# A change to a kernel

A Trainium2 kernel in raw Bass. Each change is traced through the code before it is run; then its result is given, and at the end why.

## The inputs

From the reference program:

~~~python
D_MODEL = 2048
BATCH = 1
SEQ = 256
DEPTH = 1
N_Q_HEADS = 16
N_KV_HEADS = 4
Q_GROUP = N_Q_HEADS // N_KV_HEADS
HEAD_DIM = 128
WINDOW = 128
BLOCK = 128
ATTN_WIDTH = N_Q_HEADS * HEAD_DIM
KV_WIDTH = N_KV_HEADS * HEAD_DIM
SSM_WIDTH = D_MODEL // 2
SSM_GROUP = 16
SSM_GROUPS = SSM_WIDTH // SSM_GROUP
SSM_STATE = 64
DT_MIN = 1e-3
DT_MAX = 1e-1
PEER_HEADS = 8
N_KEYS = 128
N_EXPERTS = N_KEYS * N_KEYS
PEER_QDIM = 256
PEER_HALF = PEER_QDIM // 2
PEER_TOPK = 16
PEER_TOKEN_BLOCK = 128
RMS_EPS = 1e-6
IN_WIDTH = ATTN_WIDTH + 2 * KV_WIDTH + SSM_WIDTH + 2 * D_MODEL
IN_SPLITS = (ATTN_WIDTH, ATTN_WIDTH + KV_WIDTH, ATTN_WIDTH + 2 * KV_WIDTH,
             ATTN_WIDTH + 2 * KV_WIDTH + SSM_WIDTH,
             ATTN_WIDTH + 2 * KV_WIDTH + SSM_WIDTH + D_MODEL)
DEPTH_2 = 2
GRID_W = 64
CTX_LEN = 256
Q_BLOCK = 128
ROPE_THETA = 10000.0
EPS = 1e-6
ALPHA = (2 * DEPTH_2) ** 0.25
BETA = (8 * DEPTH_2) ** -0.25
N_EVEN = (DEPTH_2 + 1) // 2
N_ODD = DEPTH_2 // 2
def setup_inputs(seed=0):
    out = dict(first_inputs(seed))
    for name, value in second_inputs(seed + 1).items():
        if name != "x":
            out[name + "_2"] = value
    return out
def setup_inputs(seed=0):
    import zlib
    import numpy as np
    out = dict(_drawn_inputs(seed))
    spreads = {}
    factors = {'mix_norm_g': 4.524,
     'q_norm_g': 8.0,
     'k_norm_g': 8.0,
     'attn_sink': 5.251,
     'ssm_a_re': 8.0,
     'ssm_b_re': 3.213,
     'ssm_b_im': 3.174,
     'ssm_c_re': 3.206,
     'ssm_c_im': 3.2,
     'ffn_norm_g': 3.051,
     'ctx_2': 8.0,
     'c_ctx_2': 4.546,
     'b_mod_2': 8.0,
     'a_q_norm_2': 8.0,
     'a_w_qb_2': 8.0,
     'a_kv_norm_2': 8.0,
     'a_w_kvb_2': 4.862,
     'c_w_in_2': 3.08,
     'c_q_norm_2': 8.0,
     'c_k_norm_2': 8.0,
     'c_w_out_2': 2.977}
    for name, (base, spread) in spreads.items():
        noise = np.random.default_rng([zlib.crc32(name.encode()), seed]).standard_normal(out[name].shape)
        drawn = base * np.exp(spread * noise) if base else spread * noise
        out[name] = __import__('jax').numpy.asarray(drawn.astype(out[name].dtype))
    for name, factor in factors.items():
        out[name] = (out[name] * factor).astype(out[name].dtype)
    return out
~~~

## The kernel

This version passes the check below. Parts that the changes do not touch are left out, as marked.

~~~python
from contextlib import ExitStack
import concourse.bass as bass
from concourse import mybir
import numpy as np
F32 = mybir.dt.float32
F32R = mybir.dt.float32r
U32 = mybir.dt.uint32
ALU = mybir.AluOpType
ACT = mybir.ActivationFunctionType
AX = mybir.AxisListType.X
P = 128
T = 256
D = 2048
KC = D // P
RING = 4
BLK = 16
# ... lines 17 to 37 left out
G0, N0, A0 = {}, {}, {}
# ... lines 39 to 41 left out
    G0[_name], N0[_name], A0[_name] = _g, _n, _a
# ... lines 43 to 58 left out
NVEC = (_v + 7) // 8 * 8
CONST = {}
# ... lines 61 to 63 left out
    CONST[_name] = (_v, _c)
    _v += _c
NCONST = _v
def at(c, i, s):
    return c if i is None or s == 0 else i * s + c
class Tile:
    def __init__(self, phase, j, i=None, per=0, dper=None, acc=1, skip=0):
        self.i, self.gs = i, per
        self.ns = per if dper is None else dper
        g0 = G0[phase] + j + skip
        self.slot, self.g0 = g0 % RING, g0
        pat = MIXED.get(phase, [True])
        jd = sum(pat[t % len(pat)] for t in range(j + skip))
        self.n0 = N0[phase] + jd
        self.par = self.n0 % 2
        self.a0 = A0[phase] + (4 * jd if phase.startswith("mla") else jd)
    def loaded(self):
        return at(16 * (self.g0 // RING + 1), self.i, 16 * self.gs // RING)
    def done(self):
        return at(self.g0 + 1, self.i, self.gs)
    def bank(self):
        return self.a0 % 4
    def bank_free(self):
        return at(self.a0 // 4 + 1, self.i, self.ns // 4)
    def next(self):
        t = Tile.__new__(Tile)
        t.i, t.gs, t.ns, t.n0 = self.i, self.gs, self.ns, self.n0 + 1
        t.g0 = DENSE_AT[t.n0] if t.n0 < NDENSE else None
        t.slot = t.g0 % RING if t.g0 is not None else None
        t.par = t.n0 % 2
        return t
# ... lines 95 to 121 left out
def build(nc, stream, vecs, consts, x_in, ctx_in, ssm_b, ssm_c, subkeys, out):
    es = ExitStack()
    with es:
        base = (nc.sbuf_base + 31) // 32 * 32
        top = nc.sbuf_usable_end
        mem = {}
        def place(name, shape, dt, off):
            n = int(np.prod(shape[1:])) * 4
            assert base + off + n <= top, (name, off + n, top - base)
            mem[name] = nc.alloc_sbuf_tensor_at(name, shape, dt, offset=base + off)
            return mem[name]
        K = 1024
        ring = place("ring", [P, RING, BLK, P], F32, 0)
        w_hi = place("w_hi", [P, 2, BLK, P], F32R, 32 * K)
        w_lo = place("w_lo", [P, 2, BLK, P], F32R, 48 * K)
# ... lines 137 to 141 left out
        Dd = (base + o + 1792 + 768 + 191) // 256 * 256 + 64 - base
        X = place("X", [P, KC, T], F32, Dd)
        h_hi = place("h_hi", [P, KC, T], F32R, Dd + 16 * K)
# ... lines 145 to 148 left out
        TA = Dd + 112 * K
        sq = place("sq", [P, 2, 4, T], F32, TA)
        rs = place("rs", [P, 2, T], F32, TA + 8 * K)
        ht = place("ht", [P, KC, T], F32, Dd + 80 * K)
# ... lines 153 to 171 left out
        _nd = CONST["nd"][0]
        rt = cst[:, _nd:_nd + 512].rearrange("p (a b c) -> p a b c", a=2, b=16)
# ... lines 174 to 177 left out
        sg = place("sg", [P, 2, 512], F32, Dd + 68 * K)
# ... lines 179 to 185 stand in the diff
        tv = place("tv", [P, 2, 16, TOPK], F32, TA + 11 * K)
        ti = place("ti", [P, 2, 16, TOPK], F32, TA + 13 * K)
        vv = place("vv", [P, 4, 2, TOPK], F32, TA + 15 * K)
        ii = place("ii", [P, 4, 2, TOPK], U32, TA + 15 * K + 512)
        mt = place("mt", [P, P], F32, TA + 16 * K)
# ... lines 191 to 198 stand in the diff
        xc = place("xc", [P, KC, T], F32, Dd + 16 * K)
# ... lines 200 to 229 left out
        csp = place("csp", [P, KC, 32], F32, Dd)
# ... lines 231 to 237 stand in the diff
            return xt(7 * (n % 2) + part)
# ... lines 239 to 250 left out
        def C(name, a=0, b=None):
            s, n = CONST[name]
            return cst[:, s + a:s + (n if b is None else b)]
        banks = es.enter_context(nc.psum_tensor("banks", [P, 8, 512], F32))
        def bank(b, n=512, a=0):
            return banks[:, b, a:a + n]
        sems = {}
        def S(name):
            if name not in sems:
                sems[name] = es.enter_context(nc.semaphore(name))
            return sems[name]
        tile_loaded = [S(f"tile_loaded{r}") for r in range(RING)]
        lo_done = [S("lo_done_pool"), S("lo_done_dve")]
        hi_done, mm_done = S("hi_done"), S("mm_done")
        acc_free = [S(f"acc_free{b}") for b in range(4)]
        HALF = BLK // 2
        def hi_split(act, t):
# ... lines 268 to 270 left out
            if t.n0 >= 2:
                act.wait_ge(mm_done, at(DENSE_AT[t.n0 - 2] + 1, t.i, t.gs))
            for h in range(2):
                s = slice(h * HALF, (h + 1) * HALF)
                act.copy(w_hi[:, t.par, s], ring[:, t.slot, s]).then_inc(hi_done, 1)
        def lo_split(eng, t, h):
            if t.g0 is None:
                return
            eng.wait_ge(hi_done, at(2 * t.n0 + 2 - h, t.i, 2 * t.ns))
            s = slice((1 - h) * HALF, (2 - h) * HALF)
            eng.tensor_tensor(w_lo[:, t.par, s], ring[:, t.slot, s], w_hi[:, t.par, s].bitcast(F32),
                              ALU.subtract).then_inc(lo_done[h], 1)
        def wait_weights(pe, t):
            for h in range(2):
                pe.wait_ge(lo_done[h], at(t.n0 + 1, t.i, t.ns))
        def dense(pe, t, xh, xl, n=T, b=None, before={}):
            if b is None:
                b = t.bank()
                pe.wait_ge(acc_free[b], t.bank_free())
            pe.wait_ge(lo_done[1], at(t.n0 + 1, t.i, t.ns))
            for k in range(BLK):
                if k in before:
                    before[k]()
                if k == HALF:
                    pe.wait_ge(lo_done[0], at(t.n0 + 1, t.i, t.ns))
                for w, x in ((w_hi, xh), (w_lo, xh), (w_hi, xl)):
                    m = pe.matmul(bank(b, n), w[:, t.par, k], x(k), start=(k == 0 and w is w_hi and x is xh),
                                  stop=(k == BLK - 1 and x is xl))
            m.then_inc(mm_done, 1)
        def xh1(k): return h_hi[:, k]
# ... lines 301 to 303 left out
        def mix_at(v, n):
# ... lines 305 to 310 stand in the diff
            for q in range(2):
                sp.dma_start(X[:, 8 * q:8 * q + 8], x_in[:, 8 * q:8 * q + 8]).then_inc(S(f"x_in{q}"), 16)
            for r in range(RING):
                sp.dma_start(ring[:, r], stream[r]).then_inc(tile_loaded[r], 16)
            with sp.Fori(1, NTILES // RING, 1) as i:
                for r in range(RING):
                    sp.wait_ge(mm_done, (i - 1) * RING + (r + 1))
                    sp.dma_start(ring[:, r], stream[i * RING + r]).then_inc(tile_loaded[r], 16)
            for g in range(NTILES // RING * RING, NTILES):
                sp.wait_ge(mm_done, g - RING + 1)
                sp.dma_start(ring[:, g % RING], stream[g]).then_inc(tile_loaded[g % RING], 16)
        @block.scalar
        def _(act):
            chain = Sig(act, S("act_chain"))
            act.dma_start(vec[:], vecs).then_inc(S("in_ready"), 16)
# ... lines 326 to 336 stand in the diff
            sqrt_table()
            for q in range(4):
# ... lines 339 to 345 stand in the diff
            def split_hi(src, dst, ready, done, n=4, w=4, b0=0):
                for q in range(n):
# ... lines 348 to 355 stand in the diff
                act.wait_ge(S("phs_ready"), c0 + 1)
                act.activation(tab[c0 % 2][:], ph[:, 0:2], ACT.Sin, scale=TURN).then_inc(S("tab_ready"), 1)
            for j in range(8):
# ... lines 359 to 363 left out
                if j == 2:
                    act.wait_ge(S("s5_dve"), 1)
                    act.activation(s5_r, s5w[:, 1], ACT.Exp).then_inc(S("s5_act"), 1)
                    act.activation(s5w[:, 6:8], s5w[:, 4:6], ACT.Sin, scale=TURN).then_inc(S("s5_act"), 1)
# ... lines 368 to 371 left out
            def mod_out(b):
                act.wait_ge(mm_done, Tile("mix", MIX * (b // 3) + mix_at((1, 4, 7)[b % 3], 1)).done())
# ... lines 374 to 377 left out
            def mix_out(c0, v):
                t = dense_slot(c0, v)
                d = 5 * c0 + (0, 2, 3, 5, 6).index(v)
                act.wait_ge(mm_done, t.done())
# ... lines 382 to 389 left out
            for c0 in range(8):
# ... lines 391 to 414 left out
                hi_split(act, dense_slot(c0, 6).next())
                mod_out(3 * c0 + 2)
            mod_back(23)
            act.wait_ge(S("rot_ready"), 2 * UNITS)
            act.dma_start(C("nd"), consts[:, _nd:_nd + 512]).then_inc(S("nd_back"), 16)
            gelu(7)
            def squares(g):
                if g:
                    act.wait_ge(S("norm5_done"), g)
                act.activation(sq5[:, 0], qku[:, 16 + g], ACT.Square)
                act.activation(sq5[:, 1:5], qku[:, 4 * g:4 * g + 4], ACT.Square).then_inc(S("sq5_ready"), 1)
# ... lines 426 to 434 left out
            for j in range(12):
# ... lines 436 to 442 left out
                act.wait_ge(mm_done, t.done())
# ... lines 444 to 448 left out
            def o_hi(q):
                act.wait_ge(S("o_ready"), 4 * q + 4)
                act.copy(h_hi[:, 4 * q:4 * q + 4], qku[:, 4 * q:4 * q + 4]).then_inc(S("o_hi_done"), 1)
            for h in range(HEADS):
# ... lines 453 to 461 left out
                if h % 2:
# ... lines 463 to 466 left out
                    act.wait_ge(mm_done, t.done())
                    act.activation(sg[:, h // 2 % 2], bank(t.bank()), ACT.Sigmoid).then_inc(S("sg_ready"), 1)
                if h in (5, 9, 13):
                    o_hi(h // 4 - 1)
            o_hi(3)
            act.wait_ge(mm_done, G0["attno"])
            act.dma_start(X[:], x_in).then_inc(S("x_back"), 16)
            for j in range(KC):
                hi_split(act, Tile("attno", j).next())
                act.wait_ge(S("merged_ready"), j + 1)
                act.copy(m_hi[:, j], gates[:, j]).then_inc(S("m_hi_done"), 1)
            def wout_square(j):
# ... lines 479 to 485 stand in the diff
                if j:
# ... lines 487 to 489 left out
            wout_square(KC - 1)
# ... lines 491 to 497 stand in the diff
                act.wait_ge(mm_done, t.done())
# ... lines 499 to 501 left out
            def down_act(t, row):
                act.wait_ge(mm_done, t.done())
                act.activation(ab[:, row], bank(t.bank(), T), ACT.Gelu).then_inc(acc_free[t.bank()], 1)
# ... lines 505 to 508 left out
            with act.Fori(0, SELECT, 1) as i:
                for j in range(4):
                    t = Tile("down0", j, i, 4)
                    hi_split(act, t.next())
                    down_act(t, i * 4 + j)
            act.wait_ge(S("sel_shifted"), 1)
            act.activation(sv[:], sv[:], ACT.Exp).then_inc(S("sel_exp"), 1)
            with act.Fori(0, 16 - SELECT, 1) as i:
                for j in range(4):
                    t = Tile("down0", j, i, 4, skip=4 * SELECT)
# ... lines 519 to 531 stand in the diff
            act.dma_start(xc[:], ctx_in).then_inc(S("ctx_loaded"), 16)
# ... lines 533 to 540 left out
            for k in range(8):
                if k >= 2:
                    act.wait_ge(S("lsum_done"), k - 1)
                act.activation(lsq[:, k % 2], lat[:, k], ACT.Square).then_inc(S("lsq_ready"), 1)
# ... lines 545 to 549 left out
            with act.Fori(0, 8, 1) as i:
# ... lines 551 to 553 left out
                act.wait_ge(mm_done, tc.done())
                act.wait_ge(S("cv_done"), at(1, i, 1))
# ... lines 556 to 558 left out
                act.wait_ge(mm_done, tg.done())
                act.activation(cvg[:], bank(tg.bank()), ACT.Silu).then_inc(S("cvg_ready"), 1)
            with act.Fori(0, 2, 1) as i:
                for j in range(4):
                    t = Tile("agate", j, i, 4)
                    hi_split(act, t.next())
                    act.wait_ge(mm_done, t.done())
# ... lines 566 to 568 left out
            for hh in range(2):
                for j in range(4 - hh):
# ... lines 571 to 575 left out
                    if j in (0, 3):
                        if j == 3:
                            act.wait_ge(S("ll_done"), 4)
                        for m in range(4):
                            dst = qn if j == 0 else qr
# ... lines 581 to 630 left out
            def k_head_act(j):
# ... lines 632 to 636 left out
                act.activation(xt(2, 2), bank(4).rearrange("p (a t) -> p a t", a=2), ACT.Sqrt, bias=V("eps"),
                               scale=1.0 / P).then_inc(S("kroot"), 1)
# ... lines 639 to 659 left out
            def gate_silu(h):
                t = Tile("attn1", h)
                act.wait_ge(mm_done, t.done())
# ... lines 663 to 684 left out
        def _(pool):
# ... lines 686 to 692 stand in the diff
            norm_lo(0)
# ... lines 694 to 736 left out
            pool.wait_ge(lo_done[1], N0["down0"] + 1)
            with pool.Fori(0, SELECT, 1) as i:
                for j in range(4):
                    for h in (1, 0):
                        lo_split(pool, Tile("down0", j, i, 4).next(), h)
# ... lines 742 to 766 stand in the diff
                for j in range(4):
                    lo_split(pool, Tile("conv", j, i, 4).next(), 0)
            with pool.Fori(0, 2, 1) as i:
# ... lines 770 to 786 left out
        def _(dve):
            chain = Sig(dve, S("dve_chain"))
            for b in range(4):
                dve.sem_inc(acc_free[b], 1)
# ... lines 791 to 797 left out
            def decay():
# ... lines 799 to 808 left out
                dve.tensor_tensor(W(5), W(9), W(8), ALU.subtract).then_inc(S("s5_dve"), 1)
            def gains():
# ... lines 811 to 823 left out
                L(dve.tensor_tensor(W(12), W(8), aim, ALU.mult))
# ... lines 825 to 840 stand in the diff
                dve.wait_ge(S(f"x_in{q}"), 16)
# ... lines 842 to 844 left out
            def cols(a, c0):
                return a[:, 8 * c0:8 * c0 + 8].unsqueeze(2).to_broadcast([P, 8, 32])
# ... lines 847 to 879 left out
            for j in range(8):
                t = Tile("u", j)
                lo_split(dve, t.next(), 1)
                dve.wait_ge(mm_done, t.done())
                dve.tensor_scalar(qku[:, 20 + j], bank(t.bank(), T), 1.0, None, ALU.mult)\
                    .then_inc(acc_free[t.bank()], 1)
# ... lines 886 to 892 stand in the diff
                if j == 3:
# ... lines 894 to 899 left out
            dve.sem_inc(S("u_ready"), 1)
# ... lines 901 to 904 left out
            dve.wait_ge(mm_done, Tile("v", 3).done())
            for tt in range(2):
                t = Tile("v", tt)
                dve.tensor_copy(v_tok[:, tt], bank(t.bank())).then_inc(acc_free[t.bank()], 1)
                dve.sem_inc(acc_free[Tile("v", 2 + tt).bank()], 1)
# ... lines 910 to 913 left out
            def demod(u):
# ... lines 915 to 921 left out
                dve.tensor_tensor(crossed, src, r[:, 1:2].to_broadcast([P, 2, T]), ALU.mult).then_inc(S("bu_free"), 1)
            def mix_add(u):
                dve.wait_ge(S("bu_free"), u + 1)
                dve.tensor_tensor(crossed[:, 1], td[:, 0], crossed[:, 1], ALU.add)
                dve.tensor_tensor(crossed[:, 0], td[:, 1], crossed[:, 0], ALU.subtract).then_inc(S("td_ready"), 1)
# ... lines 927 to 975 left out
            for j in range(12):
                lo_split(dve, Tile("gate", j).next(), 1)
                if j == 0:
                    for q in range(2):
                        dve.wait_ge(S("ya_hi_done"), q + 1)
                        dve.tensor_tensor(ya_lo[:, 4 * q:4 * q + 4], qku[:, 20 + 4 * q:24 + 4 * q],
                                          ya_hi[:, 4 * q:4 * q + 4].bitcast(F32), ALU.subtract)\
# ... lines 983 to 985 left out
                if j == 10:
                    dve.wait_ge(S("mod_read"), 24)
                    for layer in range(2):
                        L(dve.tensor_tensor(mods[:, layer], mods[:, layer],
                                            V("bmod", 48 * layer, 48).unsqueeze(2).to_broadcast([P, 48, 2]), ALU.add))
            dve.wait_ge(S("nd_back"), 16)
            def o_read(h):
                dve.wait_ge(S("pv_done"), h + 1)
                dve.tensor_copy(qku[:, h], bank(7, T)).then_inc(S("o_ready"), 1)
            def o_lo(q):
                dve.wait_ge(S("o_hi_done"), q + 1)
                s = slice(4 * q, 4 * q + 4)
                dve.tensor_tensor(h_lo[:, s], qku[:, s], h_hi[:, s].bitcast(F32), ALU.subtract)\
                    .then_inc(S("o_lo_done"), 1)
            for h in range(HEADS):
                t = Tile("glu", h)
                dve.wait_ge(S("scores_done"), h + 1)
                L(dve.scalar_tensor_tensor(sco[:].rearrange("p a t -> p (a t)"), C("nd"), V("slope", h),
                                           bank(4 + h % 2), ALU.mult, ALU.add))
# ... lines 1005 to 1016 left out
                if h % 2:
# ... lines 1018 to 1021 left out
                    dve.sem_inc(acc_free[ta.bank()], 1)
                    dve.sem_inc(acc_free[t.bank()], 1)
# ... lines 1024 to 1035 left out
            for j in range(KC):
                t = Tile("attno", j)
                lo_split(dve, t.next(), 1)
                dve.wait_ge(mm_done, t.done())
# ... lines 1040 to 1043 left out
                dve.wait_ge(acc_free[t.bank()], t.bank_free() + 1)
                dve.tensor_tensor(gates[:, j], gates[:, j], gates[:, 16 + j], ALU.add).then_inc(S("merged_ready"), 1)
                if j:
                    merged_lo(j - 1)
            merged_lo(KC - 1)
            dve.wait_ge(S("x_back"), 16)
            for j in range(KC):
                t = Tile("wout", j)
                lo_split(dve, t.next(), 1)
                dve.wait_ge(mm_done, t.done())
                dve.tensor_tensor(X[:, j], X[:, j], bank(t.bank(), T), ALU.add).then_inc(acc_free[t.bank()], 1)
            for b in range(4):
                dve.wait_ge(acc_free[b], 1 + A0["wq"] // 4)
# ... lines 1057 to 1064 left out
            def sub_top(j):
# ... lines 1066 to 1068 left out
                dve.sem_inc(S("sub_free"), 1)
# ... lines 1070 to 1081 left out
            for i in range(PH):
                for tt in range(2):
                    val1, val2, key1, key2 = (a[:, tt, bass.ds(i * 2 + f, 1), :].rearrange("p a k -> p (a k)")
# ... lines 1085 to 1098 left out
            dve.sem_inc(S("sel_shifted"), 1)
# ... lines 1100 to 1102 left out
            for tt in range(2):
                L(dve.tensor_tensor(ix[:, tt, 2].rearrange("p (h k) -> p h k", k=TOPK), sv[:, tt],
                                    mt[:, 16 + 8 * tt:24 + 8 * tt].unsqueeze(2).to_broadcast([P, PH, TOPK]), ALU.mult))
            dve.sem_inc(S("ix_ready"), 1)
            dve.wait_ge(lo_done[1], N0["down0"] + 4 * SELECT + 1)
# ... lines 1108 to 1150 stand in the diff
                        t = Tile(f"up{half}", j, i, 4)
                        e = lambda n: at(64 * half + j + n, i, 4)
                        dve.wait_ge(mm_done, at(G0[f"up{half}"] + j - 1, i, 4))
                        dve.tensor_scalar(wp_hi[:, j % 2], ab[:, i * 4 + j], 1.0, None, ALU.mult)\
                            .then_inc(S("wp_hi_done"), 1)
                        dve.wait_ge(S("wp_hi_done"), e(1))
                        dve.tensor_tensor(wp_lo[:, j % 2], ab[:, i * 4 + j], wp_hi[:, j % 2].bitcast(F32),
                                          ALU.subtract).then_inc(S("wp_ready"), 1)
                        lo_split(dve, t.next(), 1)
                dve.wait_ge(mm_done, G0[f"up{half}"] + 64)
                for b in range(8):
                    x = X[:, 2 * b:2 * b + 2]
# ... lines 1163 to 1174 stand in the diff
            dve.wait_ge(S("ctx_loaded"), 16)
# ... lines 1176 to 1189 left out
            for j in range(9):
                t = Tile("lat", j)
                lo_split(dve, t.next(), 1)
                dve.wait_ge(mm_done, t.done())
                dve.tensor_copy(lat[:, j] if j < 8 else rk[:], bank(t.bank())).then_inc(acc_free[t.bank()], 1)
                dve.wait_ge(acc_free[t.bank()], t.a0 // 4 + 2)
                dve.sem_inc(S("lat_read"), 1)
            def rotate(x, swapped, tabs, a, n, scratch):
# ... lines 1198 to 1203 stand in the diff
                dve.wait_ge(S("lroot"), f + 1)
# ... lines 1205 to 1209 left out
            dve.sem_inc(S("lat_normed"), 1)
            dve.sem_inc(S("cv_done"), 1)
            with Loop(dve, 8, {chain: 6}) as i:
# ... lines 1213 to 1216 left out
                dve.wait_ge(mm_done, tu.done())
                dve.wait_ge(S("cvc_ready"), at(1, i, 1))
                seq = lambda a: a.rearrange("p (s t) -> p s t", s=2)
                L(dve.tensor_tensor(cvu[:, :, 4:4 + T], seq(cvc[:]), seq(bank(tu.bank())), ALU.mult))
                dve.sem_inc(acc_free[tc.bank()], 1)
                dve.sem_inc(acc_free[tu.bank()], 1)
# ... lines 1223 to 1229 left out
                dve.sem_inc(acc_free[tb.bank()], 1)
                dve.wait_ge(S("cvg_ready"), at(1, i, 1))
                dve.sem_inc(acc_free[tg.bank()], 1)
                L(dve.tensor_tensor(mx[:, i], cva[:], cvg[:], ALU.mult))
                dve.sem_inc(S("cv_done"), 1)
# ... lines 1235 to 1242 left out
            for hh in range(2):
                for j in range(4 - hh):
                    t = Tile(f"mla{hh}", j)
                    lo_split(dve, t.next(), 1)
                    if j in (1, 2):
                        dve.wait_ge(mm_done, t.done())
                        for m in range(4):
                            dst = kn if j == 1 else vn
# ... lines 1251 to 1344 left out
                L(dve.tensor_tensor(a, swapped, C("rg", T, 2 * T), ALU.mult))
                L(dve.tensor_tensor(b, nrm, C("rg", 0, T), ALU.mult))
# ... lines 1347 to 1384 left out
            dve.sem_inc(S("h1_ready"), 1)
# ... lines 1386 to 1406 left out
            att_out(HEADS - 1)
# ... lines 1408 to 1422 stand in the diff
            for j in range(8):
# ... lines 1424 to 1436 left out
            for j in range(4):
                t = Tile("v", j)
                wait_weights(pe, t)
                for tt in range(2):
                    o = Tile("v", tt)
                    if j == 0:
                        pe.wait_ge(acc_free[o.bank()], o.bank_free())
# ... lines 1444 to 1447 left out
                m.then_inc(mm_done, 1)
# ... lines 1449 to 1532 left out
            for h in range(HEADS):
                t = Tile("glu", h)
                wait_weights(pe, t)
                pe.wait_ge(acc_free[t.bank()], t.bank_free())
# ... lines 1537 to 1541 left out
                m.then_inc(mm_done, 1)
# ... lines 1543 to 1551 left out
            values(HEADS - 1)
# ... lines 1553 to 1561 stand in the diff
                if j >= 2:
# ... lines 1563 to 1565 left out
            def sub_scores(j):
                t = Tile("wq", j)
                pe.wait_ge(acc_free[t.bank()], t.bank_free() + 1)
# ... lines 1569 to 1585 left out
            for n in range(3):
                for tt in range(2):
                    m = pe.transpose(bank(4 + n, P, tt * P), ix[:, tt, n], C("ident"))
# ... lines 1589 to 1606 stand in the diff
                def tile(j, i, first):
                    t = Tile(f"up{half}", j, i, 4, skip=0 if first else 4)
                    wait_weights(pe, t)
                    pe.wait_ge(S("wp_ready"), at(64 * half + j + 1 + (0 if first else 4), i, 4))
                    for k in range(BLK):
                        for n, (w, x) in enumerate(((w_hi, wp_hi), (w_lo, wp_hi), (w_hi, wp_lo))):
# ... lines 1613 to 1615 left out
                    m.then_inc(mm_done, 1)
                for j in range(4):
                    tile(j, None, True)
# ... lines 1619 to 1631 stand in the diff
            def xl2(k): return h2_lo[:, k]
# ... lines 1633 to 1636 left out
            pe.matmul(bank(5), C("perm_m"), rk[:], start=True, stop=True).then_inc(S("swap_done"), 1)
# ... lines 1638 to 1648 left out
            for hh in range(2):
                if hh:
                    pe.wait_ge(S("mpv_read"), 4)
                for j in range(4 - hh):
# ... lines 1653 to 1666 left out
                    mm.then_inc(mm_done, 1)
# ... lines 1668 to 1805 left out
def lay_out(inp):
    f = np.float32
    A = {k: np.asarray(v) for k, v in inp.items()}
# ... lines 1809 to 1828 left out
    up = A["peer_up"][0].reshape(P, P, D)
# ... lines 1830 to 1856 left out
    for nm, key in (("ssm_re", "ssm_a_re"), ("ssm_im", "ssm_a_im")):
# ... lines 1858 to 1893 left out
    putc("rm", np.concatenate([np.tile(cm, (2, 1)), np.tile(sm, (2, 1))], 1))
# ... lines 1895 to 1934 left out
~~~

## The check

Each version is built for the chip and then run in the instruction-level simulator with its race detector on. The run must end, and the outputs must be finite and agree with the reference within bounds. A version can fail by a data race, a semaphore race, a deadlock, NaN or inf, wrong values, a read of memory that it has not written, or a refusal by the build. The simulator fills memory that was never written with NaN and refuses most reads of bytes that still belong to an earlier tile.

## Change 1, to the kernel above

~~~diff
--- before.py
+++ after.py
@@ -179,7 +179,8 @@
         HE = P // 2
         ab = place("ab", [P, HE, T], F32, Dd + 48 * K)
         sk = place("sk", [P, 16, P], F32, Dd + 48 * K)
-        kt = place("kt", [P, 3, T], F32, TA)
+        kt = place("kt", [P, 2, T], F32, TA)
+        gp = place("gp", [P, 2, T], F32R, TA + 2 * K)
         ix = place("ix", [P, 2, 3, P], F32, TA + 3 * K)
         sv = place("sv", [P, 2, PH, TOPK], F32, TA + 6 * K)
         qs = place("qs", [P, 4, T], F32, TA + 7 * K)
@@ -191,8 +192,13 @@
         cand = place("cand", [P, TOPK, TOPK], F32, TA + 7 * K)
         cand2 = place("cand2", [P, TOPK, TOPK], F32, TA + 8 * K)
         eq = place("eq", [P, 2, TOPK, TOPK], F32, TA + 9 * K)
-        oh2 = place("oh2", [P, 2, 8, P], F32, TA + 3 * K)
-        oh1 = place("oh1", [P, 2, 8, HE], F32, TA + 11 * K)
+        idle = 1 - N0["up0"] % 2
+        oh2 = w_hi[:, idle].rearrange("p (n t) r -> p n t r", n=2)
+        oh1 = w_lo[:, idle].rearrange("p (n t) r -> p n t r", n=2)
+        g_hi = place("g_hi", [P, 2, 8, P], F32R, TA + 4 * K)
+        g_lo = place("g_lo", [P, 2, 8, P], F32R, 64 * K + NVEC * 4 + CONST["nd"][0] * 4)
+        stage = place("stage", [P, 2, 8, 8, 8], F32, TA + 12 * K)
+        g_in = place("g_in", [P, 2, 32, 8, 8], F32, TA)
         wp_hi = place("wp_hi", [P, 2, T], F32R, TA + 3 * K)
         wp_lo = place("wp_lo", [P, 2, T], F32R, TA + 5 * K)
         N2 = 2 * T
@@ -231,7 +237,7 @@
         mtmp = place("mtmp", [P, 512], F32, Dd + 2 * K)
         modf = mods[:].rearrange("p l m s -> p (l m s)")
         x_save = nc.dram_tensor("x_save", [P, KC, T], F32).ap()
-        print("TA left", top-(base+TA), "Dd", Dd, "nsem", None)
+        g_out = nc.dram_tensor("g_out", [8, P, 32, 64], F32).ap()
         def xt(a, n=1):
             return XX[:, a:a + n, T:N2]
         def head_slot(n, part):
@@ -305,6 +311,13 @@
             return sum(len(slot) for slot in SLOTS[:v]) + n
         def dense_slot(c0, v):
             return Tile("mix", MIX * c0 + mix_at(v, 0))
+        def gate_banks(n):
+            b = 2 * (n % 4)
+            return banks[:, b:b + 2, :].rearrange("p b (t r) -> p (b t) r", r=P)
+        def of_group(n, i, s):
+            return lambda c: at(n + c, i, s)
+        def tokens(n, i, s, a=0, m=8):
+            return slice(8 * n + a, 8 * n + a + m) if i is None else bass.ds(i * 8 * s + 8 * n + a, m)
         block = es.enter_context(nc.Block())
         @block.sync
         def _(sp):
@@ -326,11 +339,11 @@
             act.dma_start(cst[:, 0:2 * P], consts[:, 0:2 * P]).then_inc(S("in_ready"), 16)
             act.dma_start(cst[:, 2 * P:], consts[:, 2 * P:]).then_inc(S("cst_in"), 16)
             def norm_square(r, q, n, dst):
-                act.activation(dst, X[:, q:q + n], ACT.Square).then_inc(S(f"sq_ready{r}"), 1)
+                act.activation(dst, X[:, q:q + n], ACT.Square).then_inc(S("sq_ready"), 1)
             def norm_root(r, n):
-                act.wait_ge(S(f"sum_done{r}"), n)
+                act.wait_ge(S("sum_done"), n + 4 * r)
                 act.activation(rs[:, 0], bank(6, T), ACT.Sqrt, bias=V("eps"), scale=1.0 / D)\
-                    .then_inc(S(f"root{r}"), 1)
+                    .then_inc(S("root"), 1)
             def sqrt_table():
                 act.activation(small[:, 8:9], V("eps"), ACT.Sqrt)
             act.wait_ge(S("in_ready"), 32)
@@ -339,7 +352,7 @@
                 if q % 2 == 0:
                     act.wait_ge(S(f"x_in{q // 2}"), 16)
                 if q >= 2:
-                    act.wait_ge(S("sum_done0"), q - 1)
+                    act.wait_ge(S("sum_done"), q - 1)
                 norm_square(0, 4 * q, 4, sq[:, q % 2])
             hi_split(act, Tile("u", 0))
             norm_root(0, 4)
@@ -348,8 +361,8 @@
                     if ready is not None:
                         act.wait_ge(ready, q + 1 + b0)
                     act.copy(dst[:, w * q:w * q + w], src[:, w * q:w * q + w]).then_inc(done, 1)
-            split_hi(ht, h_hi, S("ht_ready0"), S("h_hi_done0"))
-            act.wait_ge(S("ht_ready0"), 4)
+            split_hi(ht, h_hi, S("ht_ready"), S("h_hi_done"))
+            act.wait_ge(S("ht_ready"), 4)
             act.dma_start(b_st[:, 0], ssm_b[0]).then_inc(S("b_loaded"), 16)
             act.dma_start(c_st[:], ssm_c[0]).then_inc(S("c_loaded"), 16)
             def tables(c0):
@@ -479,7 +492,7 @@
                 t = Tile("wout", j)
                 act.wait_ge(acc_free[t.bank()], t.bank_free() + 1)
                 if j >= 8:
-                    act.wait_ge(S("sum_done1"), j - 7)
+                    act.wait_ge(S("sum_done"), 4 + j - 7)
                 norm_square(1, j, 1, sq[:, j // 4 % 2, j % 4:j % 4 + 1])
             for j in range(KC):
                 hi_split(act, Tile("wout", j).next())
@@ -491,7 +504,7 @@
             norm_root(1, KC)
             act.wait_ge(mm_done, G0["wq"])
             act.dma_start(sk[:], subkeys).then_inc(S("sk_loaded"), 16)
-            split_hi(ht, h_hi, S("ht_ready1"), S("h_hi_done1"))
+            split_hi(ht, h_hi, S("ht_ready"), S("h_hi_done"), b0=4)
             for j in range(16):
                 t = Tile("wq", j)
                 hi_split(act, t.next())
@@ -519,13 +532,60 @@
                     hi_split(act, t.next())
                     down_act(t, i * 4 + (j + 4 * SELECT))
             act.sem_inc(S("acts_done"), 1)
+            def gates_low(n, i=None, s=0):
+                g = of_group(n, i, s)
+                act.wait_ge(S("oh1_ready"), g(1))
+                act.wait_ge(S("gate_mm"), g(1))
+                for t in range(8):
+                    act.activation(g_lo[:, n % 2, t], oh1[:, n % 2, t].bitcast(F32), ACT.Copy,
+                                   scale=gp[:, 1, tokens(n, i, s, t, 1)].bitcast(F32))
+                act.activation(g_hi[:, n % 2, 7], oh1[:, n % 2, 7].bitcast(F32), ACT.Copy,
+                               scale=gp[:, 0, tokens(n, i, s, 7, 1)].bitcast(F32)).then_inc(S("g_lo_ready"), 1)
+            def gates_stage(n, i=None, s=0):
+                g = of_group(n, i, s)
+                act.wait_ge(S("gates_in"), g(1))
+                if i is not None or n >= 2:
+                    act.wait_ge(S("g_stored"), at(16 * (n - 1), i, 16 * s))
+                act.activation(stage[:, n % 2].rearrange("p c t r -> p t c r"),
+                               gate_banks(n)[:, :, HE:P].rearrange("p t (c r) -> p t c r", c=8), ACT.Copy)\
+                    .then_inc(S("g_staged"), 1)
+            def gates_store(n, i=None, s=0):
+                act.wait_ge(S("g_staged"), of_group(n, i, s)(1))
+                d = slice(n, n + 1) if i is None else bass.ds(i * s + n, 1)
+                act.dma_start(g_out.rearrange("c r n q -> r c n q")[:, :, d],
+                              stage[:, n % 2].rearrange("p c t r -> p c (t r)").unsqueeze(2))\
+                    .then_inc(S("g_stored"), 16)
+            act.wait_ge(S("kt_ready"), 1)
+            for n in range(4):
+                gates_low(n)
+            gates_stage(0)
+            gates_stage(1)
+            gates_store(0)
+            with act.Fori(0, 7, 1) as i:
+                for n in range(4, 8):
+                    gates_low(n, i, 4)
+                    gates_stage(n - 2, i, 4)
+                    gates_store(n - 3, i, 4)
+            for n in range(30, 32):
+                gates_stage(n)
+                gates_store(n - 1)
+            gates_store(31)
+            act.dma_start(C("rm"), consts[:, CONST["rm"][0]:CONST["rm"][0] + 1024]).then_inc(S("tables_back"), 16)
+            act.dma_start(C("rg"), consts[:, CONST["rg"][0]:CONST["rg"][0] + 512]).then_inc(S("tables_back"), 16)
             up_act(0)
-            with act.Fori(0, 16, 1) as i:
-                for j in range(4):
-                    t = Tile("down1", j, i, 4)
+            act.wait_ge(mm_done, G0["down1"])
+            act.wait_ge(S("g_stored"), 16 * 32)
+            for k in range(2):
+                act.dma_start(g_in[:, k].rearrange("p n t r -> p n (t r)"), g_out[k]).then_inc(S("g_loaded"), 16)
+            for k in range(8):
+                for j in range(8):
+                    t = Tile("down1", 8 * k + j)
                     hi_split(act, t.next())
-                    down_act(t, i * 4 + j)
-            act.sem_inc(S("acts_done"), 1)
+                    down_act(t, 8 * k + j)
+                    if k and k < 7 and j == 1:
+                        act.wait_ge(S("gates_in"), 32 + 2 * k)
+                        act.dma_start(g_in[:, (k + 1) % 2].rearrange("p n t r -> p n (t r)"), g_out[k + 1])\
+                            .then_inc(S("g_loaded"), 16)
             up_act(1)
             act.wait_ge(S("spilled"), 16)
             act.dma_start(x_save, X[:]).then_inc(S("x_saved"), 16)
@@ -686,7 +746,7 @@
             def norm_lo(r):
                 for q in range(2):
                     c = slice(4 * q, 4 * q + 4)
-                    pool.wait_ge(S(f"h_hi_done{r}"), q + 1)
+                    pool.wait_ge(S("h_hi_done"), 4 * r + q + 1)
                     pool.tensor_tensor(h_lo[:, c], ht[:, c], h_hi[:, c].bitcast(F32), ALU.subtract)\
                         .then_inc(S("h_pool"), 1)
             lo_split(pool, Tile("u", 0), 0)
@@ -742,25 +802,21 @@
             with pool.Fori(0, 16 - SELECT, 1) as i:
                 for j in range(4):
                     lo_split(pool, Tile("down0", j, i, 4, skip=4 * SELECT).next(), 0)
-            def gates_pool(half):
-                if half == 0:
-                    pool.wait_ge(S("kt_ready"), 1)
-                else:
-                    pool.wait_ge(S("spilled"), 8)
-                with pool.Fori(0, 16, 1) as i:
-                    for j in range(2):
-                        b0 = lambda n: at(2 * 16 * half + j + n, i, 2)
-                        ts = bass.ds(i * 16 + 8 * j, 8)
-                        gt = kt[:, 2, ts].unsqueeze(2).to_broadcast([P, 8, HE])
-                        pool.wait_ge(S("oh1_eq"), b0(1))
-                        pool.tensor_tensor(oh1[:, j], oh1[:, j], gt, ALU.mult).then_inc(S("oh1_ready"), 1)
-            gates_pool(0)
-            for ph_, nxt in (("up0", None), ("down1", 1), ("up1", None)):
+            def gates_high(n, i=None, s=0):
+                g = of_group(n, i, s)
+                pool.wait_ge(S("oh1_ready"), g(1))
+                pool.wait_ge(S("gate_mm"), g(1))
+                w = gp[:, 0, tokens(n, i, s, 0, 7)].bitcast(F32).unsqueeze(2).to_broadcast([P, 7, P])
+                pool.tensor_tensor(g_hi[:, n % 2, 0:7], oh1[:, n % 2, 0:7].bitcast(F32), w, ALU.mult)\
+                    .then_inc(S("g_hi_ready"), 1)
+            pool.wait_ge(S("kt_ready"), 1)
+            with pool.Fori(0, 16, 1) as i:
+                for n in range(2):
+                    gates_high(n, i, 2)
+            for ph_ in ("up0", "down1", "up1"):
                 with pool.Fori(0, 16, 1) as i:
                     for j in range(4):
                         lo_split(pool, Tile(ph_, j, i, 4).next(), 0)
-                if nxt:
-                    gates_pool(1)
             for j in range(9):
                 lo_split(pool, Tile("lat", j).next(), 0)
             with pool.Fori(0, 8, 1) as i:
@@ -825,16 +881,16 @@
                 L(dve.tensor_tensor(W(11), W(11), W(12), ALU.subtract))
                 L(dve.tensor_tensor(s5_ki, W(11), W(10), ALU.mult))
             def norm_apply(r, gain):
-                dve.wait_ge(S(f"root{r}"), 1)
+                dve.wait_ge(S("root"), r + 1)
                 chain.link(dve.reciprocal(rs[:, 1], rs[:, 0]))
                 for q in range(4):
                     for k in range(4 * q, 4 * q + 4):
                         m = dve.scalar_tensor_tensor(ht[:, k], X[:, k], V(gain, k), rs[:, 1], ALU.mult, ALU.mult)
-                    m.then_inc(S(f"ht_ready{r}"), 1)
+                    m.then_inc(S("ht_ready"), 1)
             def norm_lo(r):
                 for q in range(2, 4):
                     c = slice(4 * q, 4 * q + 4)
-                    dve.wait_ge(S(f"h_hi_done{r}"), q + 1)
+                    dve.wait_ge(S("h_hi_done"), 4 * r + q + 1)
                     dve.tensor_tensor(h_lo[:, c], ht[:, c], h_hi[:, c].bitcast(F32), ALU.subtract)\
                         .then_inc(S("h_dve"), 1)
             for q in range(2):
@@ -886,7 +942,7 @@
                 if j == 0:
                     decay()
                 if j == 1:
-                    dve.wait_ge(S("ht_ready0"), 4)
+                    dve.wait_ge(S("ht_ready"), 4)
                     L(dve.memset(csp[:], 0.0))
                     dve.wait_ge(S("cs_ready"), 1)
                     dve.tensor_copy(csp[:, :, 0:2], cs[:]).then_inc(S("csp_ready"), 1)
@@ -1108,43 +1164,44 @@
             with dve.Fori(0, 16 - SELECT, 1) as i:
                 for j in range(4):
                     lo_split(dve, Tile("down0", j, i, 4, skip=4 * SELECT).next(), 1)
-            for n in range(3):
+            for n in range(2):
                 dve.wait_ge(S("ix_turned"), n + 1)
-                m = dve.tensor_copy(kt[:, n], bank(4 + n, T))
-                if n < 2:
-                    L(m)
-                else:
-                    m.then_inc(S("kt_ready"), 1)
-            dve.wait_ge(S("kt_ready"), 1)
-            def gates_dve(half):
-                dve.wait_ge(S("acts_done"), half + 1)
-                dve.wait_ge(acc_free[(A0[f"up{half}"] - 1) % 4], (A0[f"up{half}"] - 1) // 4 + 2)
-                cnt = lambda b, i, n: at(2 * 16 * half + b + n, i, 4)
-                toks = lambda b, i: slice(8 * b, 8 * b + 8) if i is None else bass.ds(i * 32 + 8 * b, 8)
-                def onehots(b, i):
-                    dve.wait_ge(S("gate_mm"), cnt(b, i, 1))
-                    key1 = kt[:, 0, toks(b, i)].unsqueeze(2).to_broadcast([P, 8, HE])
-                    io = C("iota", half * HE, half * HE + HE).unsqueeze(1).to_broadcast([P, 8, HE])
-                    dve.tensor_tensor(oh1[:, b % 2], key1, io, ALU.is_equal).then_inc(S("oh1_eq"), 1)
-                    key2 = kt[:, 1, toks(b, i)].unsqueeze(2).to_broadcast([P, 8, P])
+                dve.tensor_copy(kt[:, n], bank(4 + n, T))
+            dve.wait_ge(S("ix_turned"), 3)
+            L(dve.tensor_copy(gp[:, 0], bank(6, T)))
+            L(dve.tensor_tensor(gp[:, 1], bank(6, T), gp[:, 0].bitcast(F32), ALU.subtract))
+            dve.sem_inc(S("kt_ready"), 1)
+            dve.wait_ge(S("acts_done"), 1)
+            dve.wait_ge(acc_free[(A0["up0"] - 1) % 4], (A0["up0"] - 1) // 4 + 2)
+            def onehots(n, i=None, s=0):
+                g = of_group(n, i, s)
+                if i is not None or n >= 2:
+                    dve.wait_ge(S("g_hi_ready"), g(-1))
+                    dve.wait_ge(S("g_lo_ready"), g(-1))
+                for o, f, ready in ((oh1, 0, S("oh1_ready")), (oh2, 1, S("oh2_ready"))):
+                    if f:
+                        dve.wait_ge(S("gate_mm"), g(1))
+                    key = kt[:, f, tokens(n, i, s)].unsqueeze(2).to_broadcast([P, 8, P])
                     io = C("iota").unsqueeze(1).to_broadcast([P, 8, P])
-                    dve.tensor_tensor(oh2[:, b % 2], key2, io, ALU.is_equal).then_inc(S("oh2_ready"), 1)
-                def scale(b, i):
-                    dve.wait_ge(S("gate_mm"), cnt(b, i, 3))
-                    a = ab[:, :, toks(b, i)]
-                    dve.tensor_tensor(a, a, bank(4 + b % 4).rearrange("p (t r) -> p r t", r=HE), ALU.mult)\
-                        .then_inc(S("gates_in"), 1)
-                onehots(0, None)
-                onehots(1, None)
-                with dve.Fori(0, 7, 1) as i:
-                    for b in range(4):
-                        onehots(b + 2, i)
-                        scale(b, i)
-                for b in range(28, 32):
-                    if b < 30:
-                        onehots(b + 2, None)
-                    scale(b, None)
-                dve.wait_ge(S("gates_in"), 32 * (half + 1))
+                    dve.tensor_tensor(o[:, n % 2], key, io, ALU.is_equal).then_inc(ready, 1)
+            def scale(n, i=None, s=0):
+                dve.wait_ge(S("gate_mm"), of_group(n, i, s)(3))
+                a = ab[:, :, tokens(n, i, s)]
+                dve.tensor_tensor(a, a, gate_banks(n)[:, :, 0:HE].rearrange("p t r -> p r t"), ALU.mult)\
+                    .then_inc(S("gates_in"), 1)
+            onehots(0)
+            onehots(1)
+            onehots(2)
+            scale(0)
+            onehots(3)
+            scale(1)
+            with dve.Fori(0, 7, 1) as i:
+                for n in range(4, 8):
+                    onehots(n, i, 4)
+                    scale(n - 2, i, 4)
+            scale(30)
+            scale(31)
+            dve.wait_ge(S("gates_in"), 32)
             def up_dve(half):
                 with Loop(dve, 16, {}) as i:
                     for j in range(4):
@@ -1163,12 +1220,18 @@
                     dve.tensor_tensor(x, x, bank(b).rearrange("p (a t) -> p a t", a=2), ALU.add)\
                         .then_inc(S("spilled"), 1)
                 dve.wait_ge(S("spilled"), 8 * (half + 1))
-            gates_dve(0)
             up_dve(0)
-            with dve.Fori(0, 16, 1) as i:
-                for j in range(4):
-                    lo_split(dve, Tile("down1", j, i, 4).next(), 1)
-            gates_dve(1)
+            for k in range(16):
+                for j in range(4):
+                    t = Tile("down1", 4 * k + j)
+                    lo_split(dve, t.next(), 1)
+                dve.wait_ge(acc_free[t.bank()], t.bank_free() + 1)
+                dve.wait_ge(S("g_loaded"), 16 * (k // 2 + 1))
+                a = ab[:, 4 * k:4 * k + 4].rearrange("p r (n t) -> p r n t", t=8)
+                r = 4 * (k % 2)
+                dve.tensor_tensor(a, a, g_in[:, k // 2 % 2, :, :, r:r + 4].rearrange("p n t r -> p r n t"), ALU.mult)\
+                    .then_inc(S("gates_in"), 1)
+            dve.wait_ge(S("gates_in"), 48)
             up_dve(1)
             for layer in range(2):
                 L(dve.tensor_scalar(mods[:, layer, 16:32], mods[:, layer, 16:32], 1.0, None, ALU.add))
@@ -1198,6 +1261,7 @@
                 L(dve.tensor_tensor(scratch, swapped, C(tabs, a, a + n), ALU.mult))
                 L(dve.tensor_tensor(x, x, C(tabs, 0, n), ALU.mult))
                 L(dve.tensor_tensor(x, x, scratch, ALU.add))
+            dve.wait_ge(S("tables_back"), 32)
             dve.wait_ge(S("swap_done"), 1)
             rotate(rk[:], bank(5), "rm", N2, N2, cvc[:])
             for f in range(2):
@@ -1408,15 +1472,14 @@
             dve.wait_ge(S("att_read"), HEADS)
             dve.sem_inc(S("mixed"), 1)
             dve_out("cout", 1, T)
-        print("sems", len(sems))
         @block.tensor
         def _(pe):
             pe.wait_ge(S("in_ready"), 32)
             for q in range(4):
-                pe.wait_ge(S("sq_ready0"), q + 1)
+                pe.wait_ge(S("sq_ready"), q + 1)
                 for k in range(4):
                     m = pe.matmul(bank(6, T), C("ones"), sq[:, q % 2, k], start=(q + k == 0), stop=(q + k == 6))
-                m.then_inc(S("sum_done0"), 1)
+                m.then_inc(S("sum_done"), 1)
             def h_waits(r):
                 return {0: lambda: pe.wait_ge(S("h_pool"), 2 * r + 1), 4: lambda: pe.wait_ge(S("h_pool"), 2 * r + 2),
                         8: lambda: pe.wait_ge(S("h_dve"), 2 * r + 1), 12: lambda: pe.wait_ge(S("h_dve"), 2 * r + 2)}
@@ -1553,9 +1616,9 @@
             for j in range(KC):
                 dense(pe, Tile("attno", j), xh1, xl1, before={4 * n: o_wait(n + 1) for n in range(4)} if j == 0 else {})
             def wout_sum(j):
-                pe.wait_ge(S("sq_ready1"), j + 1)
+                pe.wait_ge(S("sq_ready"), 4 + j + 1)
                 pe.matmul(bank(6, T), C("ones"), sq[:, j // 4 % 2, j % 4], start=(j == 0), stop=(j == KC - 1))\
-                    .then_inc(S("sum_done1"), 1)
+                    .then_inc(S("sum_done"), 1)
             for j in range(KC):
                 dense(pe, Tile("wout", j), xm_hi, xm_lo,
                       before={4 * n: m_wait(4 * n + 4) for n in range(4)} if j == 0 else {})
@@ -1589,18 +1652,21 @@
                 m.then_inc(S("ix_turned"), 1)
             pe.wait_ge(S("kt_ready"), 1)
             pe.sem_inc(S("gate_mm"), 2)
-            def gates_pe(half):
-                with pe.Fori(0, 8, 1) as i:
-                    for j in range(4):
-                        b0 = lambda n: at(2 * 16 * half + j + n, i, 4)
-                        pe.wait_ge(S("oh1_ready"), b0(1))
-                        pe.wait_ge(S("oh2_ready"), b0(1))
-                        for t in range(8):
-                            m = pe.matmul(bank(4 + j, HE, t * HE), oh2[:, j % 2, t], oh1[:, j % 2, t], start=True,
-                                          stop=True)
-                        m.then_inc(S("gate_mm"), 1)
+            def gates_pe(n, i=None, s=0):
+                g = of_group(n, i, s)
+                if i is not None or n >= 4:
+                    pe.wait_ge(S("gates_in"), g(-3))
+                    pe.wait_ge(S("g_staged"), g(-3))
+                for ready in ("oh2_ready", "g_hi_ready", "g_lo_ready"):
+                    pe.wait_ge(S(ready), g(1))
+                for t in range(8):
+                    for x in (g_hi, g_lo):
+                        m = pe.matmul(gate_banks(n)[:, t], oh2[:, n % 2, t], x[:, n % 2, t], start=(x is g_hi),
+                                      stop=(x is g_lo))
+                m.then_inc(S("gate_mm"), 1)
             def up_pe(half):
-                pe.wait_ge(S("gates_in"), 32 * (half + 1))
+                pe.wait_ge(S("gates_in"), (32, 48)[half])
+                pe.wait_ge(S("g_staged"), 32)
                 for b in range(4):
                     a = A0[f"up{half}"] + b
                     pe.wait_ge(acc_free[a % 4], a // 4 + 1)
@@ -1619,13 +1685,16 @@
                 with pe.Fori(0, 15, 1) as i:
                     for j in range(4):
                         tile(j, i, False)
-            gates_pe(0)
+            for n in range(4):
+                gates_pe(n)
+            with pe.Fori(0, 7, 1) as i:
+                for n in range(4, 8):
+                    gates_pe(n, i, 4)
             up_pe(0)
             pe.wait_ge(S("spilled"), 4)
             with pe.Fori(0, 16, 1) as i:
                 for j in range(4):
                     dense(pe, Tile("down1", j, i, 4), xh1, xl1)
-            gates_pe(1)
             up_pe(1)
             pe.wait_ge(S("spilled"), 16)
             def xh2(k): return h2_hi[:, k]
~~~

### Trace

**Step 1. The hunks in order.**
- Layout: `kt` shrinks to 2 planes. `gp` (F32R) is at TA+2K. `oh2`/`oh1` become views of `w_hi`/`w_lo` at slot `idle`. `g_hi` is at TA+4K, `g_lo` over the constants from "nd", `stage` at TA+12K, `g_in` at TA.
- DRAM `g_out` [8,P,32,64] is added. Helpers `gate_banks` (two banks per group, n%4), `of_group` and `tokens` are added.
- ACT: the norm semaphores of both rounds merge. `gates_low`, `gates_stage`, `gates_store`, a reload of "rm"/"rg", loads of `g_in` under `g_loaded`, and an unrolled down1 are added.
- Pool: `gates_high` replaces `gates_pool`. `norm_lo` counts 4r+q+1.
- DVE: `gp` hi/lo, one gate pass over 32 groups, chunked scaling in down1, and a wait on `tables_back`.
- PE: merged counts, `gates_pe` with hi/lo products, waits on `g_staged`, and `gates_pe(1)` removed.

**Step 2. Merged norm semaphores.** Round 0 raises `sq_ready` to 4 and `sum_done` to 4. Round 1 adds 16 to each. `norm_root(1, KC)` waits for 16+4=20, and the square at j=8 waits for 5, which is sum j=0. `root` waits for 1 then 2. `split_hi(..., b0=4)` waits for `ht_ready` 5..8 and raises `h_hi_done` to 8; Pool waits for 5, 6 and DVE for 7, 8. The counts agree.

**Step 3. Bytes at TA.** `kt` is 0..2K, `gp` 2..4K, `ix` 3..6K, `g_hi` 4..12K, `stage` 12..16K, `g_in` 0..16K. `gp[:, 1]` lands on `ix`, but DVE first waits `ix_turned` 3, so the transposes have read it. `g_hi` is written after `kt_ready`. The end at 16K adds no space beyond `mt`.

**Step 4. Are the one-hot views free?** The first up0 tile has parity N0["up0"]%2, and `idle` is the other slot, last read by the final down0 tile. DVE waits `acts_done` 1, which follows that tile's `mm_done`. The next hi_split into the idle slot is in `up_act(0)`, behind `gates_stage(31)`, which waits `gates_in` 32. `scale(31)` needs `gate_mm` 34, so all gate matmuls are over. The lo splits wait on `hi_done`. The slot is safe.

**Step 5. Group counts.** PE starts `gate_mm` at 2, so group n ends at n+3. `onehots(2)` waits `g_hi_ready` 1, `g_lo_ready` 1 and, for `oh2`, `gate_mm` 3: group 0. In the loop at i=3, n=5 (group 17) the waits are 16, 16 and 18: group 15. The last, group 31, waits for 30, 30 and 32. `gates_high` and `gates_low` wait `gate_mm` n+1, protecting the `g_hi`/`g_lo` slot. PE group 4 waits `gates_in` 1 and `g_staged` 1, the readers of banks 0 and 1.

**Step 6. Could these waits form a cycle?** ACT runs low(0..3), stage(0), stage(1), store(0), then low(4). Low(3) needs `onehots(3)`, which needs g_lo 2 and `gate_mm` 4. Stage(2) needs scale(2), which needs `gate_mm` 5; group 2 has no bank wait. `onehots(6)` needs `gate_mm` 7, group 4, whose low precedes stage(2). The engines advance together.

**Step 7. PSUM.** Group n covers banks 2(n%4) and the next. Each matmul writes 128 columns inside one bank, and hi starts, lo stops before the next t. DVE reads columns 0:64; ACT reads 64:128 of the same banks only after `gates_in` n+1. No bank conflict results. PE first writes banks 0-3 after DVE has seen the last down0 evacuation. Banks 4-6 were read before `kt_ready`.

**Step 8. Values and shapes.** `gp` holds the rounded gate and its remainder. One-hot products keep each, so the two-term sum restores the gate. `stage` is [c,t,r], stored as 64 values per group; `g_out[k]` gives [P,32,64]. DVE reads rows r:r+4 as [P,4,32,8], the shape of `ab[:, 4k:4k+4]` split into (n t). Chunk k//2 and r=4(k%2) match row 64+4k.

**Step 9. `g_stored`.** Stage(2) waits for 16 with only store 0 issued, stage(3) for 32 with stores 0 and 1, stage(31) for 480 with 30 stores. Store(30) and store(31) may overlap, but the next wait is for the full 512. Each wait needs every increment issued so far, so no partial sum can satisfy it.

**Step 10. `g_lo` over the constants.** Its 8 KiB equals 512+1024+512 floats, the sizes of "nd", "rm" and "rg". Their order in CONST is left out. The reload follows all gate matmuls, and DVE waits for both transfers (`tables_back` 32) before `rotate`.

**Step 11. `g_in` against its neighbours.** ACT waits `mm_done` G0["down1"], so up0 has finished with `wp_hi`/`wp_lo`, and `g_stored` 512 frees `stage`. A later chunk k+1 goes into chunk k-1's slot after `gates_in` 32+2k, which covers its two reads. Up1 starts on DVE after `gates_in` 48. The slots are protected against early overwriting.

**Step 12. Does `g_loaded` identify the chunk that has landed?** ACT issues `g_out[0]` and `g_out[1]` back to back, each with `.then_inc(S("g_loaded"), 16)`. DVE at k=0 and k=1 waits `16 * (k // 2 + 1)` = 16 and reads slot 0. Two DMAs are in flight and 32 increments are possible. The Trainium skill's DMA page says that up to 16 engines finish independently, that completion is not FIFO per issuing engine, and that two in-flight DMAs sharing a semaphore can pass the first's threshold with the second's increments. Eight increments from each transfer reach 16 with chunk 0 incomplete.

**Step 13. Does a line between them close it?** The DVE wait on `acc_free` shows that ACT evacuated tile 3, which takes time but says nothing about chunk 0. ACT puts no wait between the two loads. At k=1, ACT waits `gates_in` 34, which proves only that `g_loaded` 16 was passed, and issues chunk 2 while chunk 1 may be in flight. DVE's wait for 32 is again ambiguous. The last case is the same: 112 for chunk 6 with chunk 7 possibly issued. Only 128 is exact.

**Step 14. Remaining places.** `acc_free[t.bank()]` at `bank_free()+1` proves tile 4k+3's activation, and ACT order covers the other three rows. `up_pe(1)` waits `gates_in` 48, which follows DVE's `spilled` 8. Nothing printed still waits for `acts_done` 2.

**Step 15. Weighing.** Gate arithmetic, slot protection and engine order hold. The fault is the shared `g_loaded`: a wait for 16 that increments of two unordered DMAs can meet. The likely timing lets chunk 0 land first, so correct values are plausible, but a detector that does not assume queue completion order should object at the first down1 scaling. The doubt is whether it treats DMAs of one queue as ordered. The forecast is a semaphore race.

Verdict before the run: it fails with a semaphore race (chance of passing: 36 in 100).

### Result

The version failed with a semaphore race.

~~~text
SemaphoreRace: DVE (I-7822) waits for semaphore $169 g_loaded >= 16, which can be met by Activation (I-1898) (incremented it to 16) and also by Activation (I-1899) (incremented it to 32): on hardware the wait may pass after either.
~~~

## Trying a fix

Steps 12 and 13 already found this fault. I-1898 and I-1899 are the two back-to-back `g_in` loads on Activation; DVE I-7822 waits for `g_loaded >= 16`, and the second load takes $169 to 32. Each load must follow all earlier ones' completion.

~~~diff
--- before.py
+++ after.py
@@ -577,4 +577,6 @@
             act.wait_ge(S("g_stored"), 16 * 32)
             for k in range(2):
+                if k:
+                    act.wait_ge(S("g_loaded"), 16 * k)
                 act.dma_start(g_in[:, k].rearrange("p n t r -> p n (t r)"), g_out[k]).then_inc(S("g_loaded"), 16)
             for k in range(8):
@@ -585,4 +587,5 @@
                     if k and k < 7 and j == 1:
                         act.wait_ge(S("gates_in"), 32 + 2 * k)
+                        act.wait_ge(S("g_loaded"), 16 * (k + 1))
                         act.dma_start(g_in[:, (k + 1) % 2].rearrange("p n t r -> p n (t r)"), g_out[k + 1])\
                             .then_inc(S("g_loaded"), 16)
~~~

Before chunk c is issued, ACT waits for 16c, exactly the increments of chunks 0 to c-1. Uncounted increments then follow the counted ones, so every DVE wait is unambiguous. No semaphore or byte is added, and every new wait is for loads already issued, so no cycle forms. The remaining risk is a second fault behind this one, such as the constant order under `g_lo` or the gate values; it weighs less than the clear count argument. Chance of passing: 80 in 100.

The patched version passed the check.

The run confirms that ordering the loads removes the race and that the results agree; the patched version was not run on a chip. It cures the fault at both load sites and gives up the overlap between chunk loads, though reloads still run beside down1 work. "Each load must follow all earlier ones' completion" is too strong: one semaphore per `g_in` slot would also do. No run tested either added wait alone.

## Why change 1 failed

The deciding rule comes from the Trainium skill's DMA page: a semaphore counts engines that finish independently, so a count identifies the transfers that it counts only if no other transfer can supply part of it. A later load on the same semaphore is harmless when it is ordered after the wait or after the increments counted.

Before the change these lines had no such load: the gates reached DVE through PSUM, behind `gate_mm`.

A chip could be harmed too: a mixed count can release DVE before all of chunk 0 has landed, and stale bytes would scale `ab`. The page reports such stale reads on trn2; this kernel was not run on a chip.

The trace in hindsight. Steps 12 and 13 decided it, and they hold. The last case also recounts: chunk 7 is issued after `gates_in` 44, so in the failing version it may be in flight while DVE waits 112 for chunk 6; 8 loads give 128.

The first result settles the doubt in step 15: the checker does not take these DMAs of one queue as ordered. Step 9's counts on `g_stored` (16, 32, 480, 512) hold, and the patched version passes with that semaphore unchanged. Step 10 rested on a left-out constant order, and step 4's use of `up_act(0)` on left-out lines; the pass reports no fault at either.

To carry over. When a change prefetches several DMA loads on one semaphore, list the increments that may be outstanding at each wait. A threshold below the total that may have been issued is ambiguous, even on one queue, unless the later loads are ordered after the wait or after the increments that it counts.
